# A change to a kernel

A Trainium2 kernel in Tile. Each change is traced through the code before it is run; then its result is given, and at the end why.

## The inputs

From the reference program:

~~~python
D_MODEL = 1024
BATCH = 1
SEQ = 512
DEPTH = 1
D_MIX = D_MODEL
D_GROUP = D_MIX // 4
HEAD_DIM = 64
N_HEADS = D_GROUP // HEAD_DIM
Q_BLOCK = 128
RWKV_LORA = 32
CONV_WIDTH = 4
LRU_C = 8.0
RMS_EPS = 1e-6
GN_EPS = 64e-5
N_RWKV_SHIFT = 3 * D_GROUP + 2 * RWKV_LORA
N_IN = 14 * D_GROUP + N_HEADS + 2 * RWKV_LORA
DEPTH_2 = 2
GRID_W = 64
CTX_LEN = 256
N_MIXERS = 4
GROUP_W = D_MODEL // N_MIXERS
MIX_W = N_MIXERS * GROUP_W
N_FOURIER = GROUP_W // HEAD_DIM
N_DIFF = GROUP_W // HEAD_DIM
DIFF_QK = HEAD_DIM // 2
DIFF_V = HEAD_DIM
N_NA = GROUP_W // HEAD_DIM
NA_KH_MAX = 8
NA_KW = 16
N_GMLP = GROUP_W // HEAD_DIM
CHUNK = 128
D_FF = 2816
CONV_W = 3
ROPE_BASE = 10000.0
EPS = 1e-6
IN_W = GROUP_W + 3 * GROUP_W + 3 * GROUP_W + 2 * GROUP_W
_drawn_inputs = setup_inputs
def setup_inputs(seed=0):
    out = dict(first_inputs(seed))
    for name, value in second_inputs(seed + 1).items():
        if name != "x":
            out[name + "_2"] = value
    return out
def setup_inputs(seed=0):
    import zlib
    import numpy as np
    out = dict(_drawn_inputs(seed))
    spreads = {}
    factors = {'rwkv_w2': 8.0,
     'rwkv_a0': 4.527,
     'rwkv_a2': 4.866,
     'rwkv_k_k': 4.205,
     'rwkv_k_a': 3.335,
     'rwkv_ln_g': 4.309,
     'rwkv_ln_b': 8.0,
     'lru_b_a': 8.0,
     'lru_b_x': 8.0,
     'g_mix_2': 8.0,
     'g_ffn_2': 6.663,
     'diff_qn_2': 8.0,
     'diff_kn_2': 8.0,
     'diff_lam_2': 8.0,
     'diff_subln_2': 64.0,
     'na_qn_2': 8.0,
     'na_kn_2': 8.0,
     'na_rpb_2': 64.0,
     'gmlp_norm_2': 8.0,
     'gmlp_b_2': 8.0,
     'ffn_conv_b_2': 7.089}
    for name, (base, spread) in spreads.items():
        noise = np.random.default_rng([zlib.crc32(name.encode()), seed]).standard_normal(out[name].shape)
        drawn = base * np.exp(spread * noise) if base else spread * noise
        out[name] = jnp.asarray(drawn.astype(out[name].dtype))
    for name, factor in factors.items():
        out[name] = (out[name] * factor).astype(out[name].dtype)
    return out
~~~

## The kernel

This version passes the check below. Parts that the changes do not touch are left out, as marked.

~~~python
import math
from contextlib import ExitStack, contextmanager
import numpy as np
import concourse.bass as bass
import concourse.tile as tile
from concourse import mybir
F32 = mybir.dt.float32
F32R = mybir.dt.float32r
BF16 = mybir.dt.bfloat16
AF = mybir.ActivationFunctionType
ALU = mybir.AluOpType
AX = mybir.AxisListType
P = 128
D = 1024
KT = 8
N = 512
NC_ = 256
G = 256
H = 4
DFF = 2816
NFF = 22
FF_CHUNKS = ((0, 6), (6, 6), (12, 5), (17, 5))
NEG = -1e30
KW0 = math.exp(-0.5)
RMS_EPS = 1e-6
GN_EPS = 64e-5
WIN0 = (0, 8, 24, 32)
W_BUFS = dict(wr=3, wh=2, wl=2)
N_BUFS = 5
K_A, K_B = 2, 3
B_ORDER = "rw sq st fq fo lr ad ga"
M_ORDER = ("d0 a0 n0 e1 na d1 a1 gm fo", "d0 a0 n0 e1 na d1 a1 gm fo")
B_LANES = dict(rw=18, at=5, qkv=9, wa=4)
M_LANES = dict(d=6, na=4)
M_BANKS = dict(dz=3, da="dz", nz=2, nf="nz", dt=1, nt="dt", ft="dt")
C1 = dict(norm_g=8, mu=7, w0=2, a0=2, k_k=2, k_a=2, r_k=2, ln_g=2, ln_b=2,
          conv0=2, conv1=2, conv2=2, conv3=2, conv_b=2, b_a=2, b_x=2, lam=2,
          final_g=8, b_forget=1)
C2 = dict(b_ada=48, g_mix=8, g_ffn=8, fc0=44, fc1=44, fc2=44, fcb=44, subln=1, nqn=1, nkn=1, gn=2)
R2 = dict(dqn=32, dkn=32, dlam=128)
def _offsets(spec):
    off, o = {}, 0
    for k, n in spec.items():
        off[k] = (o, n)
        o += n
    return off, o
C1_OFF, C1_N = _offsets(C1)
C2_OFF, C2_N = _offsets(C2)
R2_OFF, R2_N = _offsets(R2)
class Stream:
    def __init__(self, name, n, xd, idx, off):
        self.name, self.n, self.nt, self.idx, self.off = name, n, n // P, idx, off
        self.xd = xd
        self.x = self.y = self.r1 = None
class Kern:
    def __init__(self, ctx, tc, a, out, taps=None):
        self.ctx, self.tc, self.nc, self.a, self.out = ctx, tc, tc.nc, a, out
        self.taps = taps or {}
        self.uid = 0
        pool = lambda name, **k: ctx.enter_context(tc.tile_pool(name=name, bufs=1, **k))
        self.cp = pool("const")
        self.xp = pool("xp")
        self.hp = pool("hp")
        self.wp = pool("wp")
        self.sm = pool("sm")
        self.np = pool("np")
        self.psm = pool("psm", space=bass.MemoryType.PSUM)
        self.dp = pool("dp", space=bass.MemoryType.DRAM)
        self.lane = "n"
        self.weng, self.late = None, False
        self.ntag = "mm"
    def nm(self, s="t"):
        self.uid += 1
        return f"{s}{self.uid}"
    @contextmanager
    def phase(self, name, banks, lanes):
        with self.tc.tile_pool(name="ps_" + name, bufs=1, space=bass.MemoryType.PSUM, reuse_waits="tile") as psp, \
                self.tc.tile_pool(name="wk_" + name, bufs=1, reuse_waits="tile") as work:
            self.psp, self.work, self.banks, self.lanes = psp, work, banks, lanes
            yield
    def ps(self, shape, tag):
        if tag == "ff":
            self.uid += 1
            tag = "mm" if self.uid % 4 == 0 else tag
        if isinstance(self.banks.get(tag), str):
            tag = self.banks[tag]
        if tag == "mm":
            return self.psm.tile(shape, F32, name=self.nm("ps"), tag="mm", bufs=2)
        return self.psp.tile(shape, F32, name=self.nm("ps"), tag=tag, bufs=self.banks[tag])
    def t2(self, n=512):
        if self.lane == "n":
            t = self.np.tile([P, 512], F32, name=self.nm("t2"), tag="t2", bufs=N_BUFS)
        else:
            t = self.work.tile([P, 512], F32, name=self.nm("t2"), tag="t2" + self.lane, bufs=self.lanes[self.lane])
        return t if n == 512 else t[:, :n]
    def small(self, shape, dt=F32, tag=None, bufs=8):
        return self.sm.tile(shape, dt, name=self.nm("sm"), tag=tag or "sm" + self.lane, bufs=bufs)
    def dma(self, out, in_):
        if out.dtype == F32R:
            out = out.bitcast(F32)
        if in_.dtype == F32R:
            in_ = in_.bitcast(F32)
        self.nc.sync.dma_start(out, in_)
    def tap(self, name, src):
        if name in self.taps:
            self.nc.sync.dma_start(self.taps[name], src)
    def copy(self, out, in_):
        self.nc.any.tensor_copy(out, in_)
    def split(self, hi, lo, src, eng=None):
        self.nc.scalar.copy(hi, src)
        (eng or self.nc.vector).tensor_tensor(lo, src, hi.bitcast(F32), ALU.subtract)
    def weights(self, dram, nk):
        w, parts = nk * P, []
        for q in range(2):
            raw, hi, lo = (self.wtile(t, F32 if t == "wr" else F32R)[:, :w] for t in ("wr", "wh", "wl"))
            self.dma(raw, dram[:, q * w : (q + 1) * w])
            self.split(hi, lo, raw, self.weng)
            parts.append((hi, lo))
        return parts
    def wtile(self, tag, dt=F32):
        return self.wp.tile([P, 1024], dt, name=self.nm(tag), tag=tag, bufs=W_BUFS[tag])
# ... lines 122 to 141 left out
    def proj_b(self, dram, groups, tag="mm", at=None):
        nc = self.nc
        parts = self.weights(dram, KT)
        def step(bank, lhs, b, i, k, start, stop):
            fh, fl = lhs[2 * b + i]
            hi, lo = parts[k // 4]
            wh, wl = (t[:, (k % 4) * 256 : (k % 4 + 1) * 256] for t in (hi, lo))
            nc.tensor.matmul(bank[:, i], fh(k), wh, start=start, stop=False)
            nc.tensor.matmul(bank[:, i], fh(k), wl, start=False, stop=False)
            nc.tensor.matmul(bank[:, i], fl(k), wh, start=False, stop=stop)
        for q, (lhs, evac) in enumerate(groups):
            lhs = lhs() if callable(lhs) else lhs
            nb = len(lhs) // 2
            if at is not None:
                banks = [self.ps([P, 2, 256], tag) for _ in range(nb)]
                for k in range(KT):
                    if q == 0 and k in at:
                        at[k]()
                    for b in range(nb):
                        for i in range(2):
                            step(banks[b], lhs, b, i, k, k == 0 and i == 0, k == KT - 1 and i == 1)
                for b in range(nb):
                    evac(b, banks[b])
                continue
            for b in range(nb):
                bank = self.ps([P, 2, 256], tag)
                for i in range(2):
                    for k in range(KT):
                        step(bank, lhs, b, i, k, k == 0, k == KT - 1)
                evac(b, bank)
    def rsqrt(self, v, new):
        nc = self.nc
        y, t = new(), new()
        nc.scalar.activation(t, v, AF.Ln)
        nc.scalar.activation(y, t, AF.Exp, scale=-0.5)
        nc.vector.tensor_tensor(t, y, y, ALU.mult)
        nc.vector.scalar_tensor_tensor(t, v, -0.5, t, ALU.mult, ALU.mult)
        nc.vector.scalar_tensor_tensor(y, t, 1.5, y, ALU.add, ALU.mult)
        return y
    def rstd_small(self, ss, scale, eps, post=1.0):
        m = ss.shape[1]
        new = lambda: self.small([P, 16])[:, :m]
        v = new()
        self.nc.vector.tensor_scalar(v, ss, scale, eps, ALU.mult, ALU.add)
        y = self.rsqrt(v, new)
        if post != 1.0:
            self.nc.vector.tensor_scalar_mul(y, y, post)
        return y
    def consts(self):
        nc, cp, a = self.nc, self.cp, self.a
        ld = lambda key, shape, src=None: self._ld(cp, key, shape, src)
        self.ident = ld("ident", [P, P])
        self.c1 = ld("cols1", [P, C1_N])
        self.ones = cp.tile([P, P], F32, name="ones")
        nc.vector.memset(self.ones, 1.0)
        self.zero = cp.tile([P, 1], F32, name="zero")
        nc.vector.memset(self.zero, 0.0)
        self.hsum = ld("hsum", [P, P])
        self.caus = cp.tile([P, 2, P], BF16, name="caus")
        self.identb = cp.tile([P, P], BF16, name="identb")
        nc.vector.tensor_copy(self.identb, self.ident)
        self.identr = cp.tile([P, P], F32R, name="identr")
        nc.vector.tensor_copy(self.identr, self.ident)
    def consts2(self):
        cp = self.cp
        self.cs64 = self._ld(cp, "cs64", [P, 256])
    def _ld(self, pool, key, shape, src=None, name=None):
        t = pool.tile(shape, F32, name=name or key)
        self.dma(t, self.a[key] if src is None else src)
        return t
    def col1(self, key, j=0):
        o, n = C1_OFF[key]
        return self.c1[:, o + j : o + j + 1]
    def add_sq(self, s, k, key="ss", scale=1.0):
        sq = self.t2(s.n)
        self.nc.scalar.activation(sq, s.x[:, k, :], AF.Square, scale=scale)
        if k == 0:
            setattr(s, key, sq)
        else:
            acc = getattr(s, key)
            self.nc.vector.tensor_tensor(acc, acc, sq, ALU.add)
    def mean_sq(self, s, sums):
        nc = self.nc
        ss = self.ps([P, 4], self.ntag)[:, : s.nt]
        for t in range(s.nt):
            nc.tensor.matmul(ss[:, t : t + 1], sums[:, t * P : (t + 1) * P], self.ones[:, 0:1], start=True, stop=True)
        v = self.small([P, 4])[:, : s.nt]
        nc.vector.tensor_scalar(v, ss, 1.0 / D, RMS_EPS, ALU.mult, ALU.add)
        return v
    def spread(self, s, r):
        tp = self.ps([P, s.n], self.ntag)
        for t in range(s.nt):
            self.nc.tensor.matmul(tp[:, t * P : (t + 1) * P], r[:, t : t + 1].to_broadcast([P, P]), self.ident,
                                  start=True, stop=True)
        out = self.t2(s.n)
        self.copy(out, tp)
        return out
    def rstd(self, s):
        self.rstd_a(s)
        self.rstd_b(s)
    def rstd_a(self, s):
        s.rt = self.rsqrt(self.mean_sq(s, s.ss), lambda: self.small([P, 4])[:, : s.nt])
    def rstd_b(self, s):
        s.r = self.spread(s, s.rt)
    def norm_split(self, s, gcol, hH, hL, mcol=None):
        nc = self.nc
        for k in range(KT):
            t = self.t2(s.n)
            nc.vector.scalar_tensor_tensor(t, s.x[:, k, :], gcol(k), s.r, ALU.mult, ALU.mult)
            if mcol is None:
                self.split(hH[:, k, :], hL[:, k, :], t)
            else:
                nc.scalar.activation(hH[:, k, :], t, AF.Identity, bias=mcol(k))
                nc.vector.scalar_tensor_tensor(hL[:, k, :], t, mcol(k), hH[:, k, :].bitcast(F32),
                                               ALU.add, ALU.subtract)
    def xy(self, s):
        pool = self.xp if s.n == N else self.cxp
        return pool.tile([P, KT, s.n], F32, name=self.nm("xy"), tag="xy" + s.name, bufs=1)
    def load_x(self, s):
        s.x = self.xy(s)
        for k in range(0, KT, 2):
            self.dma(s.x[:, k : k + 2], s.xd[:, k : k + 2])
        for k in range(KT):
            self.add_sq(s, k)
    def store_x(self, s):
        s.xd = self.dp.tile([P, KT, s.n], F32, name=self.nm("xd"), tag="xd" + s.name, bufs=2)
        for k in range(0, KT, 2):
            self.dma(s.xd[:, k : k + 2], s.x[:, k : k + 2])
    def res(self, s, d):
        t = self.t2(s.n)
        self.dma(t, s.xd[:, d])
        return t
    def h_tiles(self, n, s="x"):
        pool = self.hp if n == N else self.cxp
        hH = pool.tile([P, KT, n], F32R, name=self.nm("hH"), tag="hH" + s, bufs=1)
        hL = pool.tile([P, KT, n], F32R, name=self.nm("hL"), tag="hL" + s, bufs=1)
        return hH, hL
    def transpose(self, out, in_):
        k = in_.partition_size() if hasattr(in_, "partition_size") else in_.shape[0]
        self.nc.tensor.transpose(out, in_, self.ident[:k, :k])
    def first_block(self, s, con, filler):
# ... lines 283 to 304 left out
        self.cxp = self.ctx.enter_context(self.tc.tile_pool(name="cxp", bufs=1))
# ... lines 306 to 312 left out
        def con_norm():
            self.rstd_b(con)
            self.modulated(con, 0, 0)
        for c, step in enumerate((lambda: self.load_x(con), lambda: self.rstd_a(con), con_norm, None)):
            def ev(j, q, acc, c=c):
                d = 2 * c + j
                nc.vector.tensor_tensor(x[:, d, :], self.res(s, d), acc, ALU.add)
                self.add_sq(s, d)
                self.add_sq(s, d, "sg", self.col1("final_g", d))
# ... lines 322 to 342 left out
    def final_norm(self, s):
        s.r1 = self.spread(s, s.r1)
        for k in range(KT):
            self.nc.vector.scalar_tensor_tensor(s.x[:, k, :], s.x[:, k, :], self.col1("final_g", k), s.r1,
                                                ALU.mult, ALU.mult)
        self.store_x(s)
    def gates(self, which):
        for row, c in which:
            def ev(j, s, acc, row=row):
                g = self.t2()
                self.nc.scalar.activation(g, acc, AF.Silu)
                y = self.y[:, row + j, :]
                self.nc.vector.tensor_tensor(y, y, g, ALU.mult)
            self.proj_a(self.a["win1"][c], [self.hx], ev)
    def qkv(self, cq, ck, cv):
        nc, a = self.nc, self.a
        self.lane = "qkv"
        qt, kt, v = ([self.t2() for _ in range(2)] for _ in range(3))
        self.proj_a(a["win1"][cq], [self.hx],
                    lambda j, s, acc: nc.scalar.activation(qt[j], acc, AF.Copy, scale=0.125))
        self.proj_a(a["win1"][ck], [self.hx], lambda j, s, acc: self.copy(kt[j], acc))
        self.proj_b(a["win1"][cv], [(self.lhs_x, lambda b, bank: self.copy(
            v[b].rearrange("p (i d) -> p i d", i=2), bank))])
        rows = lambda t, h: t[h // 2][h % 2 * 64 : h % 2 * 64 + 64]
        return (lambda h: rows(qt, h)), (lambda h: rows(kt, h)), lambda i: v[i // 2][:, (i % 2) * 256 : (i % 2) * 256 + 256]
    def flip(self, p, nk, tag):
        tp = self.ps([P, 512], tag)
        for kt in range(nk):
            self.transpose(tp[:, kt * P : (kt + 1) * P], p[:, kt * P : (kt + 1) * P])
        pt = self.t2()
        self.copy(pt[:, : nk * P], tp[:, : nk * P])
        return pt
    def pv_pair(self, pts, vals, g, out, grid=None, tag="at"):
        acc = self.ps([P, P], tag)
        for kt, v in enumerate(vals):
            for i in range(2):
                h = 2 * g + i
                self.nc.tensor.matmul(acc[64 * i : 64 * i + 64, :], v[:, h * 64 : h * 64 + 64],
                                      pts[i][:, kt * P : (kt + 1) * P], start=(kt == 0), stop=(kt == len(vals) - 1))
        self.copy(out, acc if grid is None else grid(acc))
    def fox(self, qkv):
        nc = self.nc
        qp, kt, v = qkv
        self.lane = "at"
        for qt in range(4):
            nk = (qt + 1) * P
            pts = []
            for h in range(H):
# ... lines 391 to 396 left out
                m, sums = self.small([P, 1]), self.small([P, 1])
                nc.vector.tensor_reduce(m, z[:, :nk], AX.X, ALU.max, negate=True)
                p = self.t2(nk)
                nc.scalar.activation(p, z[:, :nk], AF.Exp, bias=m, accum_out=sums)
                nc.vector.reciprocal(sums, sums)
                nc.vector.tensor_scalar(p, p, sums, None, ALU.mult)
                pts.append(self.flip(p, qt + 1, "at"))
# ... lines 404 to 406 left out
    def stick(self, qkv):
# ... lines 408 to 410 left out
        for qt in range(4):
            nk = (qt + 1) * P
            pts = []
            for h in range(H):
# ... lines 415 to 419 left out
                keep = self.t2(nk)
                nc.scalar.activation(keep, z[:, :nk], AF.Sigmoid, scale=-1.0)
                nc.scalar.activation(beta, z[:, :nk], AF.Sigmoid)
                nc.vector.tensor_tensor_scan(keep[:, ::-1], keep[:, ::-1],
# ... lines 424 to 429 left out
    def rwkv(self):
# ... lines 431 to 437 left out
        masks = work.tile([P, 704], BF16, name="masks")
# ... lines 439 to 448 left out
        def shift(acc, i):
            t = self.t2()
            nc.scalar.activation(t, acc, AF.Copy, scale=omu[:, i : i + 1])
            nc.vector.scalar_tensor_tensor(t[:, 1:N], acc[:, 0 : N - 1], self.col1("mu", i), t[:, 1:N],
                                           ALU.mult, ALU.add)
            return t
        low = {}
        def ev_low(j, s, acc):
# ... lines 457 to 459 left out
            else:
# ... lines 461 to 470 left out
                self.cumr = self.work.tile([P, 512], F32R, name="cumr")
# ... lines 472 to 477 left out
        fs = {}
        for key, c, i0 in (("r", 8, 0), ("k", 9, 2), ("v", 10, 4)):
            def ev(j, s, acc, key=key, i0=i0):
                fs[key, j] = shift(acc, i0 + j)
# ... lines 482 to 484 left out
    def rwkv_pair(self, hp, r, k, v, low, lora, gmask, lmask):
# ... lines 486 to 489 left out
        big = lambda tag, dt=F32, bufs=1: work.tile([P, 8, P], dt, name=self.nm(tag), tag=tag, bufs=bufs)
        kk = self.t2()
        nc.scalar.activation(kk, k, AF.Copy, scale=col("k_k"))
# ... lines 493 to 518 left out
        nc.scalar.activation(fac, fac, AF.Exp, scale=-KW0)
# ... lines 520 to 523 left out
        nc.scalar.activation(ea, sg, AF.Exp, scale=-KW0)
        er = self.t2()
        nc.scalar.activation(er, cs, AF.Exp, scale=-KW0)
        eb = cs
        nc.scalar.activation(eb, cs, AF.Exp, scale=KW0)
# ... lines 529 to 538 left out
        ar = work.tile([P, 4, 2, P], F32, name=self.nm("ar"), tag="ar", bufs=1)
# ... lines 540 to 555 left out
        gb = work.tile([P, 8, 2, P], F32, name=self.nm("gb"), tag="gb", bufs=1)
# ... lines 557 to 559 left out
        for h in range(2):
            c = slice(h * 64, h * 64 + 64)
            ga = t4(self.t2())
            for src in (be, ka):
                for b in range(0, 4, 2):
# ... lines 565 to 568 left out
                    u = slice(4 * h + b, 4 * h + b + 2)
                    if src is be:
                        nc.vector.tensor_tensor(gb[:, u], g, gm(2), ALU.mult)
                    else:
# ... lines 573 to 579 left out
        cu = work.tile([P, 8, 64], F32, name=self.nm("cu"), tag="cu", bufs=1)
        cl = work.tile([P, 8, 64], F32, name=self.nm("cl"), tag="cl", bufs=1)
# ... lines 582 to 587 left out
        def prod(lhs, rhs):
            out = self.ps([P, 4, 64], "rw")
            for b in range(4):
                for q in halves:
                    nc.tensor.matmul(out[q, b], lhs[q, b], rhs(q, b), start=True, stop=True)
            return out
        gd = [work.tile([P, 4, 64], F32, name=self.nm("gd"), tag="gd", bufs=2) for _ in range(2)]
# ... lines 595 to 614 left out
        for h, us in enumerate(hs):
# ... lines 616 to 623 left out
            for b in range(4):
                nc.tensor.matmul(px[lo, b], xx[hi, b], cu[hi, 4 * h + b], start=True, stop=True)
            nc.scalar.activation(up[lo, us, hi], px[lo], AF.Copy, scale=-1.0)
        up0 = self.ps([P, 4, 2, 64], "rw")
        for h in range(2):
            for b in range(4):
                nc.tensor.matmul(up0[:, b, h], up[:, 4 * h + b], z[:, b, h], start=True, stop=True)
        u0 = self.t2().rearrange("p (b h i) -> p b h i", b=4, h=2)
        nc.scalar.activation(u0, up0, AF.Copy, scale=-1.0)
        atp = self.ps([P, 4, P], "rw")
        for h in range(2):
# ... lines 635 to 637 left out
        at = self.t2().rearrange("p (b t) -> p b t", b=4)
        nc.scalar.activation(at, atp, AF.Copy, scale=-1.0)
        yt = self.t2()
        y4 = yt.rearrange("p (b h i) -> p b h i", b=4, h=2)
        st = None
        for b in range(4):
            if st is None:
                u = u0[:, 0]
            else:
                upz = self.ps([P, 2, 64], "rw")
                nc.tensor.matmul(upz, at[:, b, :], st, start=True, stop=True)
                u = work.tile([P, 2, 64], F32, name=self.nm("u"), tag="u", bufs=2)
                nc.vector.tensor_tensor(u, u0[:, b], upz, ALU.add)
            if b < 3:
# ... lines 652 to 655 left out
                sn = work.tile([P, P], F32, name=self.nm("sn"), tag="sn", bufs=3)
                if st is None:
                    nc.vector.scalar_tensor_tensor(sn, sp, fac[:, b : b + 1], self.hsum, ALU.mult, ALU.mult)
                else:
# ... lines 660 to 662 left out
            for h in range(2):
                un = 4 * h + b
                nc.tensor.matmul(yp[:, h], gk[:, un], tk("v", h, b), start=(h == 0), stop=False)
                nc.tensor.matmul(yp[:, h], gb[:, un, 1, :], u[:, h], start=False, stop=(h == 1 and st is None))
            if st is not None:
                nc.tensor.matmul(yp.rearrange("p h i -> p (h i)"), ar[:, b, 1, :], st, start=False, stop=True)
            nc.scalar.copy(y4[:, b], yp)
# ... lines 670 to 676 left out
        sq = self.t2()
        nc.scalar.activation(sq, yt, AF.Square)
        var = self.small([P, 8])
        nc.vector.reduce_sum(var, sq.rearrange("p (g i) -> p g i", i=64), AX.X)
# ... lines 681 to 685 left out
        yo = self.t2()
        nc.scalar.activation(yo, tp, AF.Identity, bias=col("ln_b"), scale=col("ln_g"))
        nc.vector.tensor_tensor(self.y[:, 4 + hp, :], yo, bon, ALU.add)
    def lru(self):
# ... lines 690 to 693 left out
        def ev(j, s, acc):
            col = lambda key: self.col1(key, j)
            xc = self.t2()
            nc.scalar.activation(xc, acc, AF.Identity, bias=col("conv_b"), scale=col("conv3"))
            for w in range(3):
                d = 3 - w
# ... lines 700 to 713 left out
            nc.scalar.activation(s1, s1, AF.Ln)
            nc.vector.tensor_scalar(s2, col("lam"), -1.0, 0.0, ALU.mult, ALU.max)
            nc.vector.tensor_tensor(s2, s1, s2, ALU.subtract)
            nc.vector.tensor_scalar_mul(s2, s2, 8.0)
            av = self.t2()
            th = self.t2()
            nc.scalar.activation(av, rr, AF.Exp, scale=s2)
            nc.scalar.activation(th, rr, AF.Tanh, scale=s2)
            a2 = rr
            nc.scalar.activation(a2, av, AF.Square)
            nc.vector.scalar_tensor_tensor(a2, a2, 1.0, th, ALU.add, ALU.mult)
            nc.scalar.activation(a2, a2, AF.Sqrt, scale=-1.0)
            nc.vector.tensor_tensor(ii, ii, xc, ALU.mult)
            nc.vector.tensor_tensor(ii, ii, a2, ALU.mult)
            nc.vector.tensor_tensor_scan(self.y[:, 6 + j, :], av, ii, 0.0, ALU.mult, ALU.add)
        self.proj_a(a["win1"][13], [self.hx], ev)
    def col2(self, key, j=0):
        o, n = C2_OFF[key]
        return self.c2[:, o + j : o + j + 1]
    def row2(self, key):
        o, n = R2_OFF[key]
        return self.r2[:, o : o + n]
    def layer_consts(self, li):
        a, cp = self.a, self.lp
        self.c2 = cp.tile([P, C2_N], F32, name=self.nm("c2"), tag="c2", bufs=2)
        self.dma(self.c2, a["cols2"][li])
    def layer_rows(self, li):
        self.r2 = self.lp.tile([P, R2_N], F32, name=self.nm("r2"), tag="r2", bufs=1)
        self.dma(self.r2, self.a["rows2"][li])
    def ada(self, li):
        nc, a = self.nc, self.a
        self.lane = "n"
        if li == 0:
            self.sc = self.cp.tile([P, KT, 32], F32, name="sc")
# ... lines 748 to 751 left out
        mod = self.lp.tile([P, 48, 2], F32, name=self.nm("mod"), tag="mod", bufs=2)
        for g in range(12):
            acc = self.ps([P, P], "ad")
            for k in range(KT):
                w = self.work.tile([P, 512], F32, name=self.nm("wa"), tag="wa", bufs=self.lanes["wa"])
# ... lines 757 to 760 left out
            row = self.work.tile([P, P], F32, name=self.nm("row"), tag="row", bufs=1)
# ... lines 762 to 769 left out
    def ada_rows(self, li):
        nc, a = self.nc, self.a
        mod = self.lp.tile([P, 48, 2], F32, name=self.nm("mod"), tag="mod", bufs=2)
        nc.gpsimd.memset(mod, 0.0)
        v = self.work.tile([P, 2, D], F32, name="cr")
        self.dma(v, a["ccr"])
        nc.scalar.activation(v, v, AF.Silu)
        for t in range(48):
            w = self.work.tile([P, D], F32, name=self.nm("wr"), tag="adw", bufs=2)
            self.dma(w, a["wadaT"][t])
            for i in range(2 if t < 16 else 1):
                out = self.work.tile([P, D], F32, name=self.nm("ado"), tag="ado", bufs=1)
# ... lines 782 to 786 left out
    def gain_mod(self, mod):
        nc = self.nc
        g = self.lp.tile([P, 2, KT, 2], F32, name=self.nm("gmod"), tag="gmod", bufs=2)
        for q, (key, m) in enumerate((("g_mix", 1), ("g_ffn", 4))):
            o = C2_OFF[key][0]
            nc.vector.scalar_tensor_tensor(
                g[:, q], mod[:, m * 8 : m * 8 + 8, :], 1.0,
                self.c2[:, o : o + 8].rearrange("p (c o) -> p c o", o=1).to_broadcast([P, 8, 2]),
                ALU.add, ALU.mult)
        return g
    def mcol(self, m, k, s):
        return self.mod[:, m * 8 + k, s.idx : s.idx + 1]
    def modulated(self, s, q, m):
        s.hH, s.hL = self.h_tiles(s.n, s.name)
        g = self.gmod[:, q, :, s.idx]
        if s.r1 is not None:
            g = self.lp.tile([P, KT], F32, name=self.nm("gf"), tag="gf", bufs=1)
            o, n = C1_OFF["final_g"]
            self.nc.vector.tensor_tensor(g, self.gmod[:, q, :, s.idx], self.c1[:, o : o + n], ALU.mult)
        self.norm_split(s, lambda k: g[:, k : k + 1], s.hH, s.hL, lambda k: self.mcol(m, k, s))
# ... lines 807 to 818 left out
                def side(*steps):
                    def run():
                        lane, self.lane, self.ntag = self.lane, "n", "nz"
                        for st in steps:
                            st()
                        self.lane, self.ntag = lane, "mm"
                    return run
# ... lines 826 to 829 left out
                def nb_():
                    s = con if last else lat
                    self.rstd_b(s)
                    self.modulated(s, 0, 0)
                def bufs():
                    if li == 0:
                        self.final_norm(lat)
                        lat.r1 = None
                    for s in (lat, con):
                        s.y = self.xy(s)
                at = ({K_A: side(na_)}, {K_B: side(nb_)})
                v = {}
                def d0():
                    v["d0"] = self.diff_first(li, d, [lat, con] if last else [con, lat], at, side(bufs))
                def n0():
                    v["n0"] = self.na_proj(li, lat, con, not last)
                def a0():
                    self.diff_attend(d, 0, *v["d0"])
                def na():
                    self.na(li, *v["n0"])
                def e1():
                    v["e1"] = self.diff_second(li, d)
                def d1():
                    v["d1"] = v["e1"]()
                def a1():
                    self.diff_attend(d, 1, *v["d1"])
                def gm():
                    self.gmlp(li, streams)
                def fo():
                    self.fourier(li, streams)
# ... lines 860 to 876 left out
    def layer(self, li):
        self.c2, self.mod, self.gmod = self.mods[li]
    def joint(self, tag, bufs, dt=F32, w=N + NC_, pool=None):
        return (pool or self.mp).tile([P, w], dt, name=self.nm(tag), tag=tag, bufs=bufs)
    def rhs(self, s):
        return (lambda k: s.hH[:, k, :], lambda k: s.hL[:, k, :], s.n)
    def lhs(self, s):
        return [((lambda k, i=i: s.hH[:, k, i * P : (i + 1) * P]),
                 (lambda k, i=i: s.hL[:, k, i * P : (i + 1) * P])) for i in range(s.nt)]
# ... lines 886 to 897 left out
            def ev(j, i, acc, c=c, s=streams[q]):
                d = 2 * c + j
                nc.vector.scalar_tensor_tensor(s.x[:, d, :], acc, self.mcol(2, d, s), self.res(s, d),
                                               ALU.mult, ALU.add)
                self.add_sq(s, d)
# ... lines 903 to 917 left out
            for j in range(2):
                pf = [self.t2().rearrange("p (i d) -> p i d", i=2) for _ in range(s.nt // 2)]
                for t in range(s.nt // 2):
                    pp = self.ps([P, 2, 256], "ft")
                    for i in range(2):
                        nc.tensor.matmul(pp[:, i], s.y[:, j, (2 * t + i) * P : (2 * t + i + 1) * P], self.cs64,
                                         start=True, stop=True)
                    self.copy(pf[t], pp)
                c = self.ps([P, m + 1], "mm")
                sn = self.ps([P, m - 1], "mm")
                for tt in range(s.nt):
                    nc.tensor.matmul(c, pf[tt // 2][:, tt % 2, 0:P], part(tt, 0, m + 1),
                                     start=(tt == 0), stop=(tt == s.nt - 1))
                for tt in range(s.nt):
                    nc.tensor.matmul(sn, pf[tt // 2][:, tt % 2, P:256], part(tt, 2 * m + 2, m - 1),
                                     start=(tt == 0), stop=(tt == s.nt - 1))
                sb = self.t2(m)[:, 1:]
                nc.scalar.copy(sb, sn)
                y = s.y[:, j, :]
                nc.vector.tensor_tensor(y[:, 1:m], c[:, 1:m], sb, ALU.subtract)
                nc.vector.tensor_tensor(y[:, m + 1 : s.n][:, ::-1], c[:, 1:m], sb, ALU.add)
                nc.scalar.copy(y[:, 0 : m + 1 : m], c[:, 0 : m + 1 : m])
    def gmlp(self, li, streams):
        nc, a = self.nc, self.a
        self.lane = "n"
        self.proj_a(a["win2a"][li, 1], [self.rhs(s) for s in streams],
                    lambda j, q, acc: self.copy(streams[q].y[:, 6 + j, :], acc))
        ws = self.mp.tile([P, 512], F32, name=self.nm("gws"), tag="gws", bufs=1)
        self.dma(ws, a["gws"][li])
        bs = self.mp.tile([P, 256], F32, name=self.nm("gbs"), tag="gbs", bufs=1)
        self.dma(bs, a["gbs"][li])
        fs = []
        def evv(s):
            def ev(b, bank):
                f = self.t2()
                self.copy(f.rearrange("p (i d) -> p i d", i=2), bank)
                fs.append((s, b, f))
            return ev
        self.proj_b(a["win2b"][li, 6], [(self.lhs(s), evv(s)) for s in streams])
        for t in [f for _, _, f in fs[::-1]] + [s.y[:, 6:8, :] for s in streams]:
            nc.scalar.activation(t, t, AF.Gelu_apprx_tanh)
        for s, b, f in fs:
            self.head_scale(f, f, self.head_rstd(f, 8, 1.0 / 64, RMS_EPS), 8)
            v = f.rearrange("p (i d) -> p i d", i=2)
            acc = self.ps([P, 2, 2, P], "mm")
            for j in range(2):
                for i in range(2):
                    for g in (2 * j, 2 * j + 1):
                        o = (g % 2) * 64
                        nc.tensor.matmul(acc[o : o + 64, j, i], v[:, i, g * 64 : g * 64 + 64],
                                         ws[:, g * P : (g + 1) * P], start=True, stop=True)
            t = self.t2().rearrange("p (j i q) -> p j i q", j=2, i=2)
            for j in range(2):
                nc.vector.scalar_tensor_tensor(t[:, j], acc[:, j], self.col2("gn", j),
                                               bs[:, j * P : (j + 1) * P].rearrange("p (o q) -> p o q", o=1)
                                               .to_broadcast([P, 2, P]), ALU.mult, ALU.add)
            y = s.y[:, 6:8, b * 256 : (b + 1) * 256]
            nc.vector.tensor_tensor(y, y, t.rearrange("p j i q -> p j (i q)"), ALU.mult)
    def head_rstd(self, src, nh, scale, eps, post=1.0):
        nc = self.nc
        sq = self.t2(src.shape[1])
        nc.scalar.activation(sq, src, AF.Square)
        ss = self.small([P, 16])[:, :nh]
        nc.vector.reduce_sum(ss, sq.rearrange("p (h d) -> p h d", h=nh), AX.X)
        return self.rstd_small(ss, scale, eps, post)
    def head_scale(self, out, src, r, nh):
        w = src.shape[1] // nh
        self.nc.vector.tensor_tensor(out.rearrange("p (h d) -> p h d", h=nh), src.rearrange("p (h d) -> p h d", h=nh),
                                     r.rearrange("p (h o) -> p h o", o=1).to_broadcast([P, nh, w]), ALU.mult)
    def diff_setup(self, li, lat, con, ctx_out):
        nc = self.nc
        self.lane = "d"
        dp = self.work
        lam_init = 0.8 - 0.6 * math.exp(-0.3 * li)
        dl = self.row2("dlam").rearrange("p (a b d) -> p a b d", a=2, b=2)
        pr = self.small([P, 2, 32], tag="dl", bufs=1)
        nc.vector.tensor_tensor(pr, dl[:, :, 0, :], dl[:, :, 1, :], ALU.mult)
        es = self.small([P, 2], tag="dl2", bufs=1)
        nc.vector.reduce_sum(es, pr, AX.X)
        nc.scalar.activation(es, es, AF.Exp)
        lam = self.small([P, 1], tag="lam", bufs=2)
        nc.vector.tensor_tensor(lam, es[:, 0:1], es[:, 1:2], ALU.subtract)
        nc.vector.tensor_scalar(lam, lam, lam_init, None, ALU.add)
        gains = self.small([P, 2, 32], tag="dg", bufs=1)
        nc.vector.tensor_scalar_mul(gains[:, 0], self.row2("dqn"), 32 ** -0.5)
        nc.vector.tensor_copy(gains[:, 1], self.row2("dkn"))
        cs = dp.tile([P, 4, 2, 32], F32, name=self.nm("rcs"), tag="rcs", bufs=1)
        sn = dp.tile([P, 4, 2, 32], F32, name=self.nm("rsn"), tag="rsn", bufs=1)
        bc = lambda x, w: x.rearrange("p (o d) -> p o d", o=1).to_broadcast([P, 4, w])
        for q in range(2):
            self.dma(cs[:, :, q], self.a["rope"][:, 0])
            self.dma(sn[:, :, q], self.a["rope"][:, 1])
            nc.vector.tensor_tensor(cs[:, :, q], cs[:, :, q], bc(gains[:, q], 32), ALU.mult)
            for e in range(2):
                half = sn[:, :, q, e * 16 : e * 16 + 16]
                nc.vector.tensor_tensor(half, half, bc(gains[:, q, (1 - e) * 16 : (1 - e) * 16 + 16], 16), ALU.mult)
        qs = [lat] + ([con] if ctx_out else [])
        va = dp.tile([P, 6, 256], F32, name=self.nm("va"), tag="va", bufs=1)
# ... lines 1016 to 1020 left out
    def diff_heads(self, d, s, b, bank, out=None):
# ... lines 1022 to 1026 left out
        self.head_scale(t, f, r, 16)
        o = self.t2() if out is None or s is d["lat"] else out
        h4 = lambda x: x.rearrange("p (a h d) -> p a h d", a=4, h=4)
        bc = lambda x, w: x.rearrange("p t a (o d) -> p (t a) o d", o=1).to_broadcast([P, 4, 4, w])
        if s is d["lat"]:
            tt = slice(2 * b, 2 * b + 2)
            nc.gpsimd.tensor_tensor(h4(o), h4(t), bc(cs[:, tt], 32), ALU.mult)
# ... lines 1034 to 1038 left out
            eih = lambda x, dims: x.rearrange("p (" + dims + " d) -> p e i d", e=2, i=2)
            dst = t if out is None else out
            nc.vector.tensor_tensor(eih(dst, "e i"), eih(o, "i e"), eih(t2, "i e"), ALU.add)
            return dst
# ... lines 1043 to 1047 left out
    def diff_stack(self, d, s, b, o, ks, qst):
        nc = self.nc
        w = slice(s.off + b * 256, s.off + b * 256 + 256)
        for e, (dst, hs) in enumerate(((qst, slice(0, 2)), (ks, slice(0, 3, 2)))):
# ... lines 1052 to 1054 left out
            st = self.work.tile([P, 8, 3, 32], F32R, name=self.nm("hl"), tag="hl", bufs=2)
# ... lines 1056 to 1065 left out
    def diff_operands(self):
        ks, qst = (self.work.tile([P, 4, N + NC_], F32R, name=self.nm(t), tag=t, bufs=1) for t in ("ks", "qst"))
        self.nc.gpsimd.memset(ks[96:99].bitcast(F32), 1.0)
        return ks, qst
# ... lines 1070 to 1074 left out
            def evqk(b, bank, s=s):
                self.diff_stack(d, s, b, self.diff_heads(d, s, b, bank), ks, qst)
            def evv(b, bank, s=s):
                t = s.off // P + 2 * b
                self.copy(va[:, t : t + 2], bank)
# ... lines 1080 to 1084 left out
    def diff_second(self, li, d):
        self.lane = "d"
        slot = lambda s, b: s.y[:, b, :] if s is d["lat"] else s.y[:, 0:2, :].rearrange("p a t -> p (a t)")
        self.proj_b(self.a["win2b"][li, 1], [(self.lhs(s), lambda b, bank, s=s: self.diff_heads(
            d, s, b, bank, slot(s, b))) for s in (d["lat"], d["con"])])
        def stack():
            ks, qst = self.diff_operands()
            for s in (d["lat"], d["con"]):
                for b in range(s.nt // 2):
                    self.diff_stack(d, s, b, slot(s, b), ks, qst)
            return ks, qst
        return stack
    def diff_attend(self, d, g, ks, qst):
# ... lines 1098 to 1102 left out
        for s in qs:
# ... lines 1104 to 1106 left out
            for kt in tiles:
                att = []
                for i in range(2):
                    pts = []
                    for c in range(2):
# ... lines 1112 to 1114 left out
                        pt = self.t2(s.n)
                        nc.scalar.activation(pt, z, AF.Exp)
                        pts.append(pt)
                    nc.vector.scalar_tensor_tensor(pts[0], pts[1], d["nlam"], pts[0], ALU.mult, ALU.add)
# ... lines 1119 to 1123 left out
            sq = self.t2(s.n)
            nc.scalar.activation(sq, acc, AF.Square)
            ss = self.ps([P, s.n], "dz")
            nc.tensor.matmul(ss, self.hsum, sq, start=True, stop=True)
# ... lines 1128 to 1130 left out
    def diff_stats(self, d, ks, qst):
# ... lines 1132 to 1139 left out
        def stat(z, col, e):
            nc.scalar.activation(z, z, AF.Exp, bias=mx[:, col, e : e + 1], accum_out=sm[:, col, e : e + 1])
        for s in qs:
            for c0 in range(s.off // P, s.off // P + s.nt, 2):
                lt = [qst[0:96, (c0 + i) * P : (c0 + i + 1) * P] for i in range(2)]
                z2 = self.ps([P, 2, 256], "dz")
                for i in range(2):
                    nc.tensor.matmul(z2[:, i], lt[i], ks[0:96, N : N + NC_], start=True, stop=True)
                nc.vector.tensor_reduce(mx[:, c0 : c0 + 2, 0], z2, AX.X, ALU.max, negate=True)
                for i in range(2):
                    stat(z2[:, i], c0 + i, 0)
                if s is lat:
                    for i in range(2):
                        z1 = self.ps([P, N], "dz")
                        nc.tensor.matmul(z1, lt[i], ks[0:96, 0:N], start=True, stop=True)
                        nc.vector.tensor_reduce(mx[:, c0 + i, 1:2], z1, AX.X, ALU.max, negate=True)
                        stat(z1, c0 + i, 1)
        new = lambda *dims: self.small([P, *dims])
# ... lines 1158 to 1160 left out
        nc.vector.tensor_tensor(f, bc, mx[:, :nm], ALU.subtract)
        nc.scalar.activation(f, f, AF.Exp)
        nc.vector.tensor_tensor(f, f, sm[:, :nm], ALU.mult)
        nc.vector.tensor_tensor(t, f[:, :, 0], f[:, :, 1], ALU.add)
# ... lines 1165 to 1177 left out
    def na_proj(self, li, lat, con, ctx_out):
# ... lines 1179 to 1191 left out
        def evqk(s, key):
            def ev(b, bank):
# ... lines 1194 to 1200 left out
                for g in range(2):
                    dst, src = (qp if key == "nqn" else kt)[s.name][g], tp[:, g]
                    if s is lat:
                        dst = dst.rearrange("p (c r) -> p c r", r=8)[:, :, 4 * b : 4 * b + 4]
                        src = src.rearrange("p (r c) -> p c r", c=64)
# ... lines 1206 to 1211 left out
        vc = self.mp.tile([P, 2, 256], F32, name=self.nm("nvc"), tag="nvc", bufs=1)
        vd = self.dp.tile([N, 256], F32, name=self.nm("vd"), tag="vd", bufs=1)
        vdr = vd.rearrange("(c t r) d -> r c t d", t=4, r=2)
        def evv(b, bank):
            t = self.t2().rearrange("p (i d) -> p i d", i=2)
            self.copy(t, bank)
            for rr in range(2):
                self.dma(vdr[rr][:, 2 * b : 2 * b + 2], t[rr * 64 : rr * 64 + 64])
# ... lines 1220 to 1222 left out
    def na(self, li, qs, qp, kt, vctx, vd):
        nc, a = self.nc, self.a
        self.lane = "na"
        for s in qs:
            lat = s.n == N
            for b in range(s.nt):
                if lat:
                    w = WIN0[b]
                    vw = self.mp.tile([P, 2, 256], F32, name=self.nm("nvw"), tag="nvw", bufs=2)
# ... lines 1232 to 1236 left out
                for h in range(H):
# ... lines 1238 to 1240 left out
                    if lat:
                        mm, sm = self.small([P, 2]), self.small([P, 2])
                        m = self.small([P, 1])
                        bias = self.mp.tile([P, 256], F32, name=self.nm("nb"), tag="nb", bufs=2)
# ... lines 1245 to 1249 left out
                        nc.vector.tensor_tensor_reduce(p[:, 0:256], z[:, 0:256], bias, 1.0, NEG,
                                                       ALU.add, ALU.max, mm[:, 0:1])
                        nc.vector.reduce_max(mm[:, 1:2], z[:, 256:512], AX.X)
                        nc.vector.tensor_reduce(m, mm, AX.X, ALU.max, negate=True)
                        nc.scalar.activation(p[:, 0:256], p[:, 0:256], AF.Exp, bias=m, accum_out=sm[:, 0:1])
                        nc.scalar.activation(p[:, 256:512], z[:, 256:512], AF.Exp, bias=m, accum_out=sm[:, 1:2])
                        rs = self.small([P, 1])
                        nc.vector.tensor_tensor(rs, sm[:, 0:1], sm[:, 1:2], ALU.add)
                    else:
                        m, rs = self.small([P, 1]), self.small([P, 1])
                        z = self.ps([P, 256], "nz")
                        nc.tensor.matmul(z, q, kt["c"][g][c, :], start=True, stop=True)
                        nc.vector.tensor_reduce(m, z, AX.X, ALU.max, negate=True)
                        p = self.t2(256)
                        nc.scalar.activation(p, z, AF.Exp, bias=m, accum_out=rs)
                    nc.vector.reciprocal(rs, rs)
                    nc.vector.tensor_scalar(p, p, rs, None, ALU.mult)
                    pts.append(self.flip(p, len(vals), "nf"))
# ... lines 1268 to 1275 left out
    def ffn(self, li, streams):
        nc, lat = self.nc, streams[0]
        last = len(FF_CHUNKS) - 1
        U = {}
        def norm(q, m, nli):
            def b():
                self.rstd_b(lat)
                self.layer(nli)
                self.modulated(lat, q, m)
                self.layer(li)
            return [lambda: self.rstd_a(lat), b]
# ... lines 1287 to 1313 left out
    def ffn_up(self, li, ci, streams, U, steps=()):
        nc = self.nc
        f0, nf = FF_CHUNKS[ci]
        for f in range(f0, f0 + nf):
            z = {}
            def ev(j, q, acc, f=f):
# ... lines 1320 to 1322 left out
                zz = self.work.tile([P, n], F32, name=self.nm("z"), tag=f"z{j}" + s.name, bufs=2)
                nc.scalar.activation(zz, acc, AF.Identity, bias=self.col2("fcb", t), scale=self.col2("fc1", t))
                nc.vector.scalar_tensor_tensor(zz[:, 1:], acc[:, : n - 1], self.col2("fc0", t), zz[:, 1:],
                                               ALU.mult, ALU.add)
# ... lines 1327 to 1333 left out
                uH = self.work.tile([P, n], F32R, name=self.nm("uH"), tag="uH" + s.name, bufs=8)
                uL = self.work.tile([P, n], F32R, name=self.nm("uL"), tag="uL" + s.name, bufs=8)
# ... lines 1336 to 1346 left out
            def ev(j, q, acc, c=c):
                d, s = 2 * c + j, streams[q]
                nc.vector.scalar_tensor_tensor(s.x[:, d, :], acc, self.mcol(5, d, s), s.x[:, d, :],
                                               ALU.mult, ALU.add)
                if norm:
                    self.add_sq(s, d)
            self.proj_a(self.a[f"dn2_{ci}"][li, c], rh, ev, nk=nf, tag="ff")
def _cols(v):
    v = np.asarray(v, np.float32).reshape(-1)
    return v.reshape(-1, P).T
def _chunks_b(w):
    k, m = w.shape
    return np.ascontiguousarray(
        w.reshape(k // P, P, m // 256, 256).transpose(2, 1, 0, 3).reshape(m // 256, P, (k // P) * 256))
def _chunks_a(w):
    k, m = w.shape
    return np.ascontiguousarray(
        w.reshape(k // P, P, m // 256, 2, P).transpose(2, 1, 3, 0, 4).reshape(m // 256, P, (k // P) * 256))
def _xt(x):
    n = x.shape[0]
    return np.ascontiguousarray(x.T.reshape(KT, P, n).transpose(1, 0, 2))
def _win1(w):
    z = lambda n: np.zeros((D, n), w.dtype)
    c = lambda o, n=G: w[:, o : o + n]
    rw = 2052
    parts = [c(0), c(256), c(512), c(768), c(1028), c(1284), c(1540), c(1796),
             c(rw), c(rw + 256), c(rw + 512),
             np.concatenate([c(rw + 768, 64), z(64), c(1024, 4), z(124)], axis=1),
             c(2884), c(3140), c(3396)]
    return np.stack([(_chunks_b if q in (2, 6) else _chunks_a)(t)[0] for q, t in enumerate(parts)])
def _cols1(i):
    pad = lambda v, n: np.concatenate([np.asarray(v, np.float32).reshape(-1), np.zeros(n - np.size(v), np.float32)])
    cw = i["lru_conv_w"][0]
    src = dict(norm_g=i["norm_g"], mu=pad(i["rwkv_mu"], 896), w0=i["rwkv_w0"], a0=i["rwkv_a0"], k_k=i["rwkv_k_k"],
               k_a=i["rwkv_k_a"], r_k=i["rwkv_r_k"], ln_g=i["rwkv_ln_g"], ln_b=i["rwkv_ln_b"],
               conv0=cw[0], conv1=cw[1], conv2=cw[2], conv3=cw[3], conv_b=i["lru_conv_b"], b_a=i["lru_b_a"],
               b_x=i["lru_b_x"], lam=i["lru_lambda"], final_g=i["final_g"], b_forget=pad(i["b_forget"], 128))
    return np.ascontiguousarray(np.concatenate([_cols(src[k]) for k in C1], axis=1))
def _lora(w2, a2):
    out = np.zeros((P, 2 * G), np.float32)
    out[0:32, :G] = w2
    out[32:64, G:] = a2
    return out
def _lruw(wa, wx):
    out = np.zeros((P, 4, P), np.float32)
    for q, w in enumerate((wa, wx)):
        for j in range(2):
            for i in range(2):
                out[i * 64 : i * 64 + 64, 2 * q + j, i * 64 : i * 64 + 64] = w[2 * j + i]
    return out.reshape(P, 4 * P)
# ... lines 1397 to 1418 left out
def _arrays1(i):
    a = {}
    a["xT"] = _xt(i["x"][0])
    a["win1"] = _win1(i["w_in"][0])
    a["wout1"] = _chunks_a(i["w_out"][0])
    a["cols1"] = _cols1(i)
    a["lora"] = _lora(i["rwkv_w2"][0], i["rwkv_a2"][0])
    a["lruw"] = _lruw(i["lru_w_a"][0], i["lru_w_x"][0])
    return a
def _cols2(i, li):
    fc = i["ffn_conv_2"][li]
    src = dict(b_ada=i["b_ada_2"][li], g_mix=i["g_mix_2"][li], g_ffn=i["g_ffn_2"][li], fc0=fc[0], fc1=fc[1],
               fc2=fc[2], fcb=i["ffn_conv_b_2"][li], subln=np.tile(np.asarray(i["diff_subln_2"][li]), 2),
               nqn=np.tile(np.asarray(i["na_qn_2"][li]), 2), nkn=np.tile(np.asarray(i["na_kn_2"][li]), 2),
               gn=np.asarray(i["gmlp_norm_2"][li]).reshape(-1))
    return np.concatenate([_cols(src[k]) for k in C2], axis=1)
def _rows2(i, li):
    src = dict(dqn=i["diff_qn_2"][li], dkn=i["diff_kn_2"][li], dlam=i["diff_lam_2"][li])
    row = np.concatenate([np.asarray(src[k]).reshape(-1) for k in R2])
    return np.broadcast_to(row, (P, row.size))
# ... lines 1439 to 1502 left out
def _prepare(i):
    a = {}
    for part in (_arrays1(i), _arrays2(i), _const(), _const2()):
        a.update(part)
    return {k: np.ascontiguousarray(v, dtype=np.float32) for k, v in a.items()}
# ... lines 1508 to 1534 left out
def _body(tc, a, out, taps=None):
    with ExitStack() as ctx:
        kern = Kern(ctx, tc, a, out, taps)
        kern.lp = ctx.enter_context(tc.tile_pool(name="lp", bufs=1))
# ... lines 1539 to 1542 left out
        def filler():
            kern.layer_consts(0)
            kern.mods = [kern.ada(0)]
        kern.first_block(lat, con, filler)
        kern.second_block(lat, con)
def kernel(**inputs):
# ... lines 1549 to 1553 left out
    args = {k: nc.dram_tensor(f"in_{k}", v.shape, mybir.dt.from_np(v.dtype), kind="ExternalInput").ap()
            for k, v in arrays.items()}
    out = nc.dram_tensor("out_0", (P, KT, N), F32, kind="ExternalOutput").ap()
# ... lines 1557 to 1563 left out
~~~

## The check

Each version is built for the chip and then run in the instruction-level simulator with its race detector on. The run must end, and the outputs must be finite and agree with the reference within bounds. A version can fail by a data race, a semaphore race, a deadlock, NaN or inf, wrong values, a read of memory that it has not written, or a refusal by the build. The simulator fills memory that was never written with NaN and refuses most reads of bytes that still belong to an earlier tile. Tile gives a tile its slot at its first write; tiles of one tag take their slots in the order in which the code first writes them, while other ready work may be reordered; a deadlock over slots is found when the kernel is built.

## Change 1, to the kernel above

~~~diff
--- before.py
+++ after.py
@@ -27,6 +27,7 @@
 WIN0 = (0, 8, 24, 32)
 W_BUFS = dict(wr=3, wh=2, wl=2)
 N_BUFS = 5
+G_ENG = lambda nc: nc.vector
 K_A, K_B = 2, 3
 B_ORDER = "rw sq st fq fo lr ad ga"
 M_ORDER = ("d0 a0 n0 e1 na d1 a1 gm fo", "d0 a0 n0 e1 na d1 a1 gm fo")
@@ -954,9 +955,14 @@
                 fs.append((s, b, f))
             return ev
         self.proj_b(a["win2b"][li, 6], [(self.lhs(s), evv(s)) for s in streams])
-        for t in [f for _, _, f in fs[::-1]] + [s.y[:, 6:8, :] for s in streams]:
-            nc.scalar.activation(t, t, AF.Gelu_apprx_tanh)
+        for s in streams:
+            if s is streams[0]:
+                for j in range(2):
+                    self.gelu(s.y[:, 6 + j, :])
+            else:
+                self.gelu(s.y[:, 6:8, :].rearrange("p j t -> p (j t)"))
         for s, b, f in fs:
+            self.gelu(f)
             self.head_scale(f, f, self.head_rstd(f, 8, 1.0 / 64, RMS_EPS), 8)
             v = f.rearrange("p (i d) -> p i d", i=2)
             acc = self.ps([P, 2, 2, P], "mm")
@@ -973,6 +979,16 @@
                                                .to_broadcast([P, 2, P]), ALU.mult, ALU.add)
             y = s.y[:, 6:8, b * 256 : (b + 1) * 256]
             nc.vector.tensor_tensor(y, y, t.rearrange("p j i q -> p j (i q)"), ALU.mult)
+    def gelu(self, x):
+        nc = self.nc
+        t = self.t2(x.shape[1])
+        c = 2.0 * math.sqrt(2.0 / math.pi)
+        nc.scalar.activation(t, x, AF.Square)
+        G_ENG(nc).scalar_tensor_tensor(t, t, 1.0 / 0.044715, x, ALU.add, ALU.mult)
+        nc.scalar.activation(t, t, AF.Exp, scale=-0.044715 * c)
+        nc.vector.tensor_scalar(t, t, 1.0, None, ALU.add)
+        nc.vector.reciprocal(t, t)
+        nc.vector.tensor_tensor(x, x, t, ALU.mult)
     def head_rstd(self, src, nh, scale, eps, post=1.0):
         nc = self.nc
         sq = self.t2(src.shape[1])
~~~

### Trace

1. The diff, in order.
 - Hunk 1 adds `G_ENG = lambda nc: nc.vector`, a module name used only in the new method.
 - Hunk 2 removes the loop of `Gelu_apprx_tanh` activations over the `f` tiles and over `s.y[:, 6:8, :]`. It adds calls of `self.gelu` on rows 6 and 7 of the first stream, on a flattened view of the second stream's rows 6:8, and on each `f` at the head of the `fs` loop.
 - Hunk 3 adds `gelu(x)`: one `t2` tile, two ScalarE activations and four VectorE instructions, in place on `t` and finally on `x`. It touches tag `t2` of pool `np` (`N_BUFS = 5`) and no PSUM.

2. Names. `math` is imported at the top; `G_ENG` is at module level; `gelu` is a method of `Kern`, and no printed method has that name. `self.lane = "n"` is set at the start of `gmlp`, so `self.t2` goes to `self.np`. All new names are bound before use.

3. Shapes, first stream. `ffn` prints `nc, lat = self.nc, streams[0]`, which shows that method's streams start with the latent one, with n = 512. The list passed to `gmlp` is made in `second_block`, whose lines are partly left out; the same convention is the plain reading. For lat, `s.y[:, 6 + j, :]` is [128, 512], so `x.shape[1]` is 512 and `t2(512)` returns the whole tile. j = 0 covers row 6 and j = 1 covers row 7: the 1024 columns of the old single activation.

4. Shapes, second stream. con has n = 256 and `y` of shape [P, 8, 256]. Rows 6:8 are adjacent, and "p j t -> p (j t)" gives 512 columns with stride 1. `t2(512)` again matches. When the list holds lat alone, the else branch does not run. An `f` is `self.t2()`, hence [128, 512]; the first, middle and last `fs` entries (lat b=0, lat b=1, con b=0) all give 512. No index leaves its tile.

5. Is the formula the tanh gelu? The old function is 0.5x(1 + tanh(a)), with a = sqrt(2/pi)(x + 0.044715x³), which equals x / (1 + exp(−2a)). The code: `Square` gives x². `scalar_tensor_tensor(t, t, 1.0 / 0.044715, x, ALU.add, ALU.mult)` gives (x² + 22.364)·x. The `Exp` scale is −0.044715·c with c = 2·sqrt(2/pi) = 1.5958, so the exponent is −c(0.044715x³ + x) = −2a. Then +1, reciprocal, times x. At x = 1: (1 + 22.364)·1 = 23.364; times −0.07136 gives −1.667; exp 0.1888; 1/1.1888 = 0.8412, the known gelu(1). Sign and constants hold.

6. What happens at the extremes? For large positive x, exp goes to 0 and the result is x. For negative x the exponent passes 88.7 when |x| + 0.0447|x|³ exceeds about 55.6, that is near x = −10.1. `g_mix_2` is multiplied by 8, so such pre-activations may occur; the unscaled gains are not printed. Then exp is +inf, +1 stays inf, the reciprocal is 0, and x·0 is −0, the right limit to rounding. A NaN would need 0·inf or inf−inf: the multiplicand x is finite, and t is 0 by then. So outputs stay finite. What remains is whether an inf inside a scratch tile is itself rejected; the check's statement speaks of the outputs being finite, while its list also names NaN or inf. This stays as a risk.

7. Order within `gelu`. ScalarE writes t, VectorE rewrites t reading x, ScalarE Exp, then VectorE +1, reciprocal, and multiply into x. Each pair shares t or x, and Tile derives the waits from those accesses. The Trainium skill's VectorE page warns that its pipeline drain does not make a same-engine read after write safe; the last three instructions are such a chain on t, and Tile tracks them by tile history as it does for `rsqrt`. x's earlier writer is `self.copy` in the evacuations, tracked likewise, and the later readers (`head_rstd`, the final multiply into `y`) follow in code order.

8. Operand rules. t and x are in SBUF, F32, on 128 partitions starting at 0, so both VectorE inputs start in one quadrant and no cross-quadrant hold arises. Immediates 22.36 and 1.0 are fp32. In-place outputs coincide exactly with their input, not partially, so the two-port split hazard does not apply. Legal.

9. Slots of tag `t2`. After `proj_b`, up to three `f` are live: 512/128/2 = 2 for lat, 1 for con. That leaves 2 of 5. Is a deadlock possible? If slots were a strict ring, the y tiles would take 3, 4, then slot 0, still owned by the first `f`, whose release needs its own later gelu. But Tile takes slots from a free pool, so a released slot 3 or 4 serves the third y tile. Each gelu's t depends only on x and finishes on its own, releasing its slot.

10. The `fs` loop, with 3 `f` live in the first trip: gelu's t takes one slot and frees; `sq` in `head_rstd` takes one and frees after `reduce_sum`; then the `t` after the matmul. At most 5 are held even with two scratch tiles overlapping. The middle trip has two `f`, the last has one. First-write order equals code order, and no later scratch tile is needed to release an earlier one. Other lane-n holders, such as `s.r`, are read in `norm_split` long before; the order string puts `gm` after `a1`. No cycle.

11. Removed order. The old loop ran gelu over all `f` before any `head_scale`; now each `f` gets its own gelu immediately before `head_rstd(f...)`. `f` is consumed only in its own trip, so none is read raw. The y rows are gelued before the loop that multiplies them. Nothing is left without its activation, and none is activated twice.

12. Tables. `Exp` and `Square` are used throughout the kernel; `_place_table_sets` is left out, and nothing printed ties it to the gelu entry. SBUF grows by nothing, since the tag keeps 5 slots.

13. Weighing. No certain fault was met. The riskiest new access is the third y scratch tile while three `f` are held, closed by the free-pool allocation and by gelu's self-contained t. The residual risk is +inf in scratch for x below about −10, which `nc.vector.reciprocal(t, t)` turns into 0. The forecast is a pass, with inf on the way as the main alternative.

Verdict before the run: it passes the check (chance of passing: 75 in 100).

### Result

The version produced NaN or inf.

~~~text
NonfiniteError: dt.float32@t21620_7699_set:[[512, 128], [1, 512]]_acted has 7586 nonfinite elements, 11.5753173828125%
~~~

## Trying a fix

Step 6 found this fault: the `Exp` overflows for x below about −10. The message's "_acted" fits that activation's output; 7586 of its 128 × 512 elements are nonfinite, hence 11.575%. The repair must bound the cubic from below before `Exp`; clamping afterwards comes too late.

~~~diff
--- before.py
+++ after.py
@@ -986,4 +986,5 @@
         nc.scalar.activation(t, x, AF.Square)
         G_ENG(nc).scalar_tensor_tensor(t, t, 1.0 / 0.044715, x, ALU.add, ALU.mult)
+        nc.vector.tensor_scalar(t, t, -1000.0, None, ALU.max)
         nc.scalar.activation(t, t, AF.Exp, scale=-0.044715 * c)
         nc.vector.tensor_scalar(t, t, 1.0, None, ALU.add)
~~~

With t at least −1000, the exponent is at most about 71.4 and `Exp` at most about 1e31, finite; its reciprocal is near 1e-31, so clamped elements still come out as zero to rounding. The clamp bites only below x of about −9.25. It works in place and adds no tile. A second fault hidden behind the overflow, in slots or values, is the remaining risk, and it weighs little. Chance of passing: 91 in 100.

The patched version passed the check.

The run confirms that bounding t before `Exp` removes the nonfinite values and that the outputs stay within bounds; the patched version was not run on a chip. It cures the overflow and keeps the whole change, at one more VectorE instruction per `gelu` call. Clamped elements come out as tiny negative values instead of −0. The values of t that the clamp met were not printed.

## Why change 1 failed

The rule comes from the check: its list of faults names NaN or inf, and the run shows that an inf in an intermediate tile is enough, before `nc.vector.reciprocal(t, t)` could turn it into 0. The removed `Gelu_apprx_tanh` activation protected these lines, since it wrote no such exponential to a tile. By IEEE arithmetic the product would be −0, a harmless value; no chip run tests that.

The trace in hindsight. Step 6 reached the overflow, the right threshold and even the input factor `'g_mix_2': 8.0`, but left open whether an inf in a scratch tile is itself rejected. The check lists "NaN or inf" among the faults, apart from its demand that the outputs be finite, and step 13 nevertheless ranked the inf as residual, called the third y scratch tile the riskiest access and forecast a pass; the run refutes that weighing.

The magnitude was also left open. With normalised inputs, a gain of about 8 after the factor, a modulation that changes little and projection weights of about 1/√1024 (all assumptions, since the unscaled gain, the modulation values and the weights are not printed), pre-activations spread by about 8, and about a tenth lie below −10.06. Under these assumptions overflow was to be expected rather than rare.

Step 6 also took the reciprocal of inf to be 0 on this engine, which no run tested. The patched version passed with the slots, shapes and order of `gelu` otherwise as the trace read them, so steps 3, 4 and 9 to 11 are not contradicted.

To carry over. When a built-in activation is rewritten through `Exp`, bound the exponent over the scaled inputs and test each intermediate for overflow, because this checker rejects an inf in a tile even where the final product would be finite.
